# A change to a kernel

A Trainium2 kernel in raw Bass. Each change is traced through the code before it is run; then its result is given, and at the end why.

## The inputs

From the reference program:

~~~python
D_MODEL = 2048
BATCH = 1
SEQ = 256
DEPTH = 1
DEC_BATCH = 8
DEC_SEQ = 4
PAST_LEN = 2048
PAGE_SIZE = 128
CONV_WIDTH = D_MODEL // 2
CONV_K = 3
POOL_WIDTH = D_MODEL // 2
POOL_WINDOWS = (2, 4, 8, 16)
N_POOL_GROUPS = 4
POOL_GROUP = POOL_WIDTH // N_POOL_GROUPS
POOL_STATE = 15
CHUNK = 128
GMLP_WIDTH = D_MODEL // 2
GMLP_HEAD = 128
GMLP_HEADS = GMLP_WIDTH // GMLP_HEAD
N_BRANCH = 3
IN_COLS = 3 * CONV_WIDTH + POOL_WIDTH + 2 * GMLP_WIDTH + N_BRANCH * D_MODEL
N_GROUPS_MOE = 4
EXP_PER_GROUP = 4
N_EXPERTS = N_GROUPS_MOE * EXP_PER_GROUP
TOP_K = 2
D_FF_EXPERT = D_MODEL // 4
EPS = 1e-6
kernel_name = 'hybrid_conv_pool_gmlp_hmoe_step'
_drawn_inputs = setup_inputs
def setup_inputs(seed: int = 0) -> dict:
    key = jax.random.key(seed)
    ks = jax.random.split(key, 32)
    f32 = jnp.float32
    def nrm(k, shape, scale=1.0):
        return jax.random.normal(k, shape, f32) * scale
    D = D_MODEL
    return {
        'x_prompt': nrm(ks[0], (BATCH, SEQ, D)),
        'x_sample': nrm(ks[1], (DEC_BATCH, DEC_SEQ, D)),
        'c_prompt': nrm(ks[2], (BATCH, D)),
        'c_sample': nrm(ks[3], (DEC_BATCH, D)),
        'state_conv': nrm(ks[4], (DEPTH, DEC_BATCH, CONV_K - 1, CONV_WIDTH)),
        'state_pool': nrm(ks[5], (DEPTH, DEC_BATCH, POOL_STATE, POOL_WIDTH)),
        'w_ada': nrm(ks[6], (DEPTH, D, 6 * D), 0.2 * D ** -0.5),
        'b_ada': nrm(ks[7], (DEPTH, 6 * D), 0.01),
        'g_norm1': 1.0 + nrm(ks[8], (DEPTH, D), 0.05),
        'w_in': nrm(ks[9], (DEPTH, D, IN_COLS), D ** -0.5),
        'conv_w': nrm(ks[10], (DEPTH, CONV_K, CONV_WIDTH), CONV_K ** -0.5),
        'pool_w': nrm(ks[11], (DEPTH, N_POOL_GROUPS, POOL_GROUP, POOL_GROUP), POOL_GROUP ** -0.5),
        'pool_scale': 1.0 + nrm(ks[12], (DEPTH, POOL_WIDTH), 0.1),
        'g_v': 1.0 + nrm(ks[13], (DEPTH, GMLP_WIDTH), 0.05),
        'w_s': nrm(ks[14], (DEPTH, GMLP_HEADS, CHUNK, CHUNK), CHUNK ** -0.5),
        'b_s': 1.0 + nrm(ks[15], (DEPTH, GMLP_HEADS, CHUNK), 0.1),
        'w_br': nrm(ks[16], (DEPTH, N_BRANCH, CONV_WIDTH, D), CONV_WIDTH ** -0.5),
        'w_o': nrm(ks[17], (DEPTH, D, D), D ** -0.5),
        'g_norm2': 1.0 + nrm(ks[18], (DEPTH, D), 0.05),
        'w_rg': nrm(ks[19], (DEPTH, D, N_GROUPS_MOE), D ** -0.5),
        'b_rg': nrm(ks[20], (DEPTH, N_GROUPS_MOE), 0.01),
        'w_re': nrm(ks[21], (DEPTH, D, N_EXPERTS), D ** -0.5),
        'b_re': nrm(ks[22], (DEPTH, N_EXPERTS), 0.01),
        'w_gate': nrm(ks[23], (DEPTH, N_EXPERTS, D, D_FF_EXPERT), D ** -0.5),
        'w_up': nrm(ks[24], (DEPTH, N_EXPERTS, D, D_FF_EXPERT), D ** -0.5),
        'w_down': nrm(ks[25], (DEPTH, N_EXPERTS, D_FF_EXPERT, D), D_FF_EXPERT ** -0.5),
        'g_final': 1.0 + nrm(ks[26], (D,), 0.05),
    }
def setup_inputs(seed=0):
    import zlib
    import numpy as np
    out = dict(_drawn_inputs(seed))
    spreads = {}
    factors = {'b_ada': 2.971,
     'pool_scale': 4.403,
     'b_s': 4.389,
     'g_norm2': 4.323,
     'b_rg': 8.0,
     'b_re': 8.0}
    for name, (base, spread) in spreads.items():
        noise = np.random.default_rng([zlib.crc32(name.encode()), seed]).standard_normal(out[name].shape)
        drawn = base * np.exp(spread * noise) if base else spread * noise
        out[name] = __import__('jax').numpy.asarray(drawn.astype(out[name].dtype))
    for name, factor in factors.items():
        out[name] = (out[name] * factor).astype(out[name].dtype)
    return out
~~~

## The kernel

This version passes the check below. Parts that the changes do not touch are left out, as marked.

~~~python
from contextlib import ExitStack
import concourse.bass as bass
from concourse import mybir
from concourse.bass import ds
F32 = mybir.dt.float32
F32R = mybir.dt.float32r
I32 = mybir.dt.int32
ALU = mybir.AluOpType
ACT = mybir.ActivationFunctionType
AX_X = mybir.AxisListType.X
P = 128
D = 2048
KT = D // P
TP = 256
NB, NL = 8, 4
TS = NB * NL
T = TP + TS
TT = [(0, P), (P, P), (TP, TS)]
NSEQ = 1 + NB
W = D // 2
WT = W // P
NPAR = 4
PST = 15
HALF = 8
NSPL = 3
NE, EPG, NG = 16, 4, 4
NR = NG + NE
# ... lines 28 to 34 stand in the diff
SQ_BEFORE = 5
ADA1_BLOCKS = 8
ADA_CHUNKS = 4
MIX_TILES = 48
MIX_RING = 6
# ... lines 40 to 47 left out
SH1, SC1, GT1, SH2, SC2, GT2 = (KT * i for i in range(6))
class Tally:
    def __init__(self, eng, sem):
        self.eng, self.sem, self.n, self.at = eng, sem, 0, None
# ... lines 52 to 56 left out
    def link(self, ins):
        ins.then_inc(self.sem, 1)
        self.after()
    def after(self):
        if self.at is None:
            self.n += 1
            self.eng.wait_ge(self.sem, self.n)
        else:
            self.k += 1
            self.eng.wait_ge(self.sem, self.reg * self.per + (self.at + self.k))
def build(nc, x_in, c_in, conv_in, pool_in, par_in, inv_in, w_ada, w_mix, w_gt, w_br, w_o, pool_w, w_s, b_s,
          w_r, b_r, w_gate, w_up, w_down, y_out, conv_out, pool_out, v_out):
    ctx = ExitStack()
    with ctx:
# ... lines 71 to 73 left out
        def size(shape):
            n = 4
            for s in shape[1:]:
                n *= s
            return n
        def region(off, end, *parts):
            out = []
            for name, shape, dt in parts:
                out.append(at(name, off, shape, dt))
                off += (size(shape) + 31) // 32 * 32
            assert off <= end, (parts[0][0], off, end)
            return out
        UNITS = [(t_, q) for q in range(4) for t_ in range(3)]
        BANK_OF = (2, 3, 4, 5, 6, 7, 4, 5, 6, 7, 2, 3)
# ... lines 88 to 90 left out
        o_h = o_s + 2 * NSPL * HALF * P * 4 + 2 * KB
        o_y = o_h + 2 * KT * T * 4
        o_p = o_y + 3 * KT * T * 4
        o_end = 229344 - base
# ... lines 95 to 98 left out
        dring = [at(f"dring{k}", 8 * KB * k, [P, D]) for k in range(12)]
        wst, = region(48 * KB, 52 * KB, ("wst", [P, WT, P], F32))
        merged, = region(o_m, o_s, ("merged", [P, KT, T], F32))
        o_x = o_m
        zzs, cst, ctmp, pp, pa, pb_, pps0, pps1, pst0, pst1 = region(
# ... lines 104 to 109 left out
        vsq, = region(o_x, o_x + 12 * KB, ("vsq", [P, WT, T], F32))
        vtok, = region(o_x, o_x + 12 * KB, ("vtok", [P, 3, W], F32))
        bd, bs = region(o_x + 12 * KB, o_s, ("bd", [TS, WT, TS], F32), ("bs", [P, WT, P], F32))
        wh, wl = region(o_s, o_h, ("wh", [P, NSPL, HALF, P], F32R), ("wl", [P, NSPL, HALF, P], F32R))
        hh, hl = region(o_h, o_y, ("hh", [P, KT, T], F32R), ("hl", [P, KT, T], F32R))
        mh, ml = region(o_h, o_y, ("mh", [P, KT, T], F32R), ("ml", [P, KT, T], F32R))
        proj, = region(o_y, o_p, ("proj", [P, MIX_TILES, T], F32))
        ysp, = region(o_y, o_p, ("ysp", [P, MIX_TILES, T], F32R))
# ... lines 118 to 131 stand in the diff
            ("w4", [P, 4], F32), ("br", [P, NR], F32), ("valid", [P, 3], F32), ("lg", [P, 3, NR], F32),
# ... lines 133 to 139 stand in the diff
        a1, a2, v_var, v_rs, v_t = region(
            o_q2, o_end, ("a1", [P, KT, NSEQ], F32), ("a2", [P, KT, NSEQ], F32), ("v_var", [P, T], F32),
            ("v_rs", [P, T], F32), ("v_t", [P, T], F32))
# ... lines 143 to 150 stand in the diff
            return tlo_a[0:TS, f0:f0 + n] if f0 < TLO_A else tlo_b[0:TS, f0 - TLO_A:f0 - TLO_A + n]
        print('FREE', o_end - o_q)
        bank = [ctx.enter_context(nc.psum_tensor(f"bank{k}", [P, 512], F32)) for k in range(8)]
        def sem(name):
            return ctx.enter_context(nc.semaphore(name))
        x_loaded, c_loaded, par_loaded, mixpar_loaded, x1_loaded = (
            sem(n) for n in ("x_loaded", "c_loaded", "par_loaded", "mixpar_loaded", "x1_loaded"))
        slot_loaded = [sem(f"slot_loaded{k}") for k in range(12)]
        mix_loaded = [sem(f"mix_loaded{k}") for k in range(MIX_RING)]
        br_loaded = sem("br_loaded")
        ada_loaded = [sem("ada_loaded0"), sem("ada_loaded1")]
        pps_loaded = [sem("pps_loaded0"), sem("pps_loaded1")]
        stores = sem("stores")
        pst_stored = [sem("pst_stored0"), sem("pst_stored1")]
        v_stored, conv_stored = sem("v_stored"), sem("conv_stored")
        w_used = sem("w_used")
        ada_used = sem("ada_used")
        ada_sel = sem("ada_sel")
        sums_done, pool_mm, vtr_done, mix_mm = (sem(n) for n in ("sums_done", "pool_mm", "vtr_done", "mix_mm"))
        logit_sums, logits_done, htr_done, rank_done = (sem(n) for n in ("logit_sums", "logits_done", "htr_done", "rank_done"))
        gath_done, tr_done, st_done, scat_done, moe_used = (
            sem(n) for n in ("gath_done", "tr_done", "st_done", "scat_done", "moe_used"))
        sq_ready, std_ready, part_ready, hh_ready, hi_ready = (
            sem(n) for n in ("sq_ready", "std_ready", "part_ready", "hh_ready", "hi_ready"))
        hp_ready = sem("hp_ready")
# ... lines 176 to 190 stand in the diff
        def mix_unit(it, k):
            if k >= 2 * MIX_RING:
                it, k = it + 1, k - 2 * MIX_RING
            s, h = k // 2, k % 2
            return (mixw[s][:, HALF * h:HALF * (h + 1), :], mix_loaded[s], it * 16 + 16, it * (2 * MIX_RING) + k, k % NSPL)
# ... lines 196 to 205 left out
                v, k = v + 1, k - 6
            s, h = k // 2, k % 2
            return (mixw[s][:, HALF * h:HALF * (h + 1), :], mix_loaded[s], v * 16 + 16 * (MIX_IT + KT + 1),
                    v * 6 + (WO_BASE + k), k % NSPL)
        def mix_then_gates(it, k):
# ... lines 211 to 217 stand in the diff
        @block.sync
        def _(sp):
            sp.dma_start(xa[:], x_in).then_inc(x_loaded, 16)
            sp.dma_start(cT[:], c_in).then_inc(c_loaded, 16)
            sp.dma_start(par[:], par_in).then_inc(par_loaded, 16)
# ... lines 223 to 229 left out
            with sp.Fori(0, 3) as it:
                for k in range(8):
                    sp.wait_ge(ada_used, it * 8 + (k + 1))
                    sp.dma_start(ring8[k][:], ada_src(ds(it + (1 + 4 * (k // 4)), 1), k % 4))\
# ... lines 234 to 249 left out
            with sp.Fori(1, MIX_IT) as it:
                for k in range(MIX_RING):
                    sp.wait_ge(lo_ready, it * 12 + (2 * k + 2 - 12))
                    sp.dma_start(mixw[k][:], w_mix[ds(it * MIX_RING + k, 1)].rearrange("a p k c -> p (a k) c"))\
                        .then_inc(mix_loaded[k], 16)
            def gate_load(ot, n, at_value):
                sp.wait_ge(lo_ready, at_value)
                sp.dma_start(mixw[n][:], w_gt[ds(ot * 3 + n, 1)].rearrange("a p k c -> p (a k) c"))\
                    .then_inc(mix_loaded[n], 16)
            def br_load(ot):
                sp.wait_ge(lo_ready, ot * GATE_HALVES + MIX_HALVES)
                sp.dma_start(brw[:], w_br[ds(ot, 1)].rearrange("a p k c -> p (a k) c")).then_inc(br_loaded, 16)
            def ada_load(ot, j):
                sp.wait_ge(ada_used, ot * 4 + (32 + j - 1))
                sp.dma_start(adaw[j % 2][:], ada_src(ds(ot + ADA1_BLOCKS, 1), j))\
# ... lines 265 to 301 left out
            sp.wait_ge(merged_ready, KT + 1)
# ... lines 303 to 314 left out
            with sp.Fori(1, NE) as n:
                for c in range(12):
                    sp.wait_ge(moe_used, n * 12 + (c + 1 - 12))
                    expert_load(n, c)
            sp.wait_ge(rounds_ready, 1)
            rounds = sp.value_load(rnd[0:1, 0:1], min_val=1, max_val=-(-T // CAP))
            with sp.If(rounds > 1):
                with sp.Fori(1, rounds) as r:
                    with sp.Fori(0, NE) as n:
                        for c in range(12):
                            sp.wait_ge(moe_used, r * (12 * NE) + n * 12 + (c + 1 - 12))
                            expert_load(n, c)
            for q in range(4):
                sp.wait_ge(y_ready, q + 1)
# ... lines 329 to 336 left out
        def _(gp):
# ... lines 338 to 357 left out
            select(bd[:], [[0, WT], [1, TS]], 0, -1, ALU.is_ge, 0.0).then_inc(masked, 1)
# ... lines 359 to 364 left out
            for f in range(WT):
# ... lines 366 to 383 left out
                gp.tensor_tensor(yl, bg, yh.bitcast(F32), ALU.subtract).then_inc(ya_ready, 1)
# ... lines 385 to 411 left out
                chain.link(gp.tensor_tensor(p_t[:, 0:TP], mean[:, 16:NPP], pp[:, 16:NPP], ALU.subtract))
                gp.tensor_tensor(p_s, mean_s[:, :, 16:20], ps_[:, :, 16:20], ALU.subtract).then_inc(d_ready, 1)
# ... lines 414 to 419 left out
            for f in range(WT):
# ... lines 421 to 424 left out
                gp.tensor_tensor(ysp[:, 4 * f + 2, :], proj[:, 4 * f + 2, :],
                                 ysp[:, 4 * f + 3, :].bitcast(F32), ALU.subtract).then_inc(ybs_ready, 1)
            gp.wait_ge(v_stored, 16)
            gp.wait_ge(vtr_done, 6)
            for f in range(WT):
# ... lines 430 to 432 left out
                gp.tensor_tensor(ysp[:, 5 * WT + f, :], proj[:, 5 * WT + f, :],
                                 ysp[:, 4 * WT + f, :].bitcast(F32), ALU.subtract).then_inc(ycs_ready, 1)
            gp.wait_ge(ada_sel, ADA1_BLOCKS + KT + 1)
# ... lines 436 to 443 left out
            gp.tensor_tensor(hs, hs, v_rs[:, TP:T].unsqueeze(1).broadcast_to([P, KT, TS]), ALU.mult)\
                .then_inc(hs_ready, 1)
            hs4 = hs.rearrange("p f (b l) -> p f b l", l=NL)
            gp.wait_ge(hs_ready, 1)
            gp.tensor_tensor(hs4, hs4, mod[:, SH2:SH2 + KT, 1:NSEQ].unsqueeze(3).broadcast_to([P, KT, NB, NL]),
                             ALU.add).then_inc(hs_ready, 1)
# ... lines 450 to 466 stand in the diff
            for f in range(3, KT, 4):
                chain.link(gp.tensor_scalar(h2[:, f, :], x1[:, f, :], par[:, C_GF + f:C_GF + f + 1], 0.0, ALU.mult, ALU.add))
            gp.wait_ge(rs_ready, 2)
            for f in range(3, KT, 4):
                gp.tensor_tensor(h2[:, f, :], h2[:, f, :], v_rs[:], ALU.mult).then_inc(yp_ready, 1)
        @block.scalar
        def _(act):
            act.sem_inc(tile_saved, MIX_RING)
            act.sem_inc(sig_ready, 3)
            for s in from_one["scalar"]:
                act.sem_inc(s, 1)
            def split_hi(unit):
# ... lines 479 to 481 left out
                act.activation(wh[:, b], src, ACT.Copy).then_inc(hi_ready, 1)
# ... lines 483 to 485 left out
            def save_part(n):
                act.wait_ge(ada_used, n * 4 + 4)
                act.wait_ge(ada_sel, n + 1)
                act.activation(part[:], bank[6][:], ACT.Copy).then_inc(part_ready, 1)
# ... lines 490 to 499 left out
            for q in range(4):
# ... lines 501 to 504 left out
                act.activation(hh[:, 4 * q:4 * q + 4, :], xa[:, 4 * q:4 * q + 4, :], ACT.Copy).then_inc(hh_ready, 1)
            for k in range(NSPL):
                split_hi(mix_unit(0, k))
            def mix_step(it, s, unit):
                split_hi(unit(it, 2 * s + 3))
                act.wait_ge(w_used, it * 12 + (2 * s + 2 + NSPL))
                act.activation(proj[:, ds(it * MIX_RING + s, 1), :].rearrange("p a t -> p (a t)"),
                               bank[s][:, 0:T], ACT.Copy).then_inc(tile_saved, 1)
# ... lines 513 to 516 left out
            def save_vtok(u):
                tt, half_ = u // 2, u % 2
                n = TT[tt][1]
# ... lines 520 to 522 left out
            for s in range(MIX_RING):
                mix_step(MIX_IT - 1, s, mix_then_gates)
                if s == 0:
                    for f in range(WT):
                        act.wait_ge(pool_mm, f + 1)
                        act.activation(proj[:, 4 * f + 2, :], bank[6 + f % 2][:, 0:T], ACT.Copy,
# ... lines 529 to 538 left out
            def merged_heads(q):
                act.wait_ge(merged_ready, 4 * q + 4 + 1)
                act.activation(mh[:, 4 * q:4 * q + 4, :], merged[:, 4 * q:4 * q + 4, :], ACT.Copy).then_inc(mh_ready, 1)
            def gates_step(ot, unit):
                for n in range(3):
                    split_hi(unit(ot, 2 * n + 3))
                    act.wait_ge(w_used, ot * GATE_HALVES + (MIX_HALVES + 2 * n + 2 + NSPL))
                    act.wait_ge(merged_ready, ot + 1)
# ... lines 547 to 563 left out
            for f in range(KT):
                act.wait_ge(h_ready, 4 + f + 1)
                act.activation(h2[:, f, 0:TP], h2[:, f, 0:TP], ACT.Identity, bias=mod[:, SH2 + f, 0:1])\
                    .then_inc(hp_ready, 1)
            act.wait_ge(logit_sums, 1)
            act.activation(lgp[:], bank[1][:, 0:T], ACT.Copy).then_inc(lgp_ready, 1)
            def take(u):
                t_, q = UNITS[u]
                n = TT[t_][1]
                act.wait_ge(htr_done, u + 1)
                b = bank[BANK_OF[u]]
                if u not in BY_GPSIMD:
                    last = act.activation(thi[0:n, t_, 512 * q:512 * q + 512], b[0:n, :], ACT.Copy)
                else:
# ... lines 578 to 584 stand in the diff
            act.wait_ge(exp_in, 1)
            act.activation(sc[:, :, 31:36], sc[:, :, 26:31], ACT.Exp).then_inc(exp_ready, 1)
            for u in range(8, 12):
                take(u)
            def experts(i):
                for q in range(4):
                    act.wait_ge(gath_done, i * 8 + (2 * q + 1) + 1)
                    act.activation(xg[:, 4 * q:4 * q + 2, :],
                                   bank[4].rearrange("p (a n) -> p a n", a=2) if q % 2 == 0 else
                                   bank[6].rearrange("p (a n) -> p a n", a=2), ACT.Copy).then_inc(xg_a, 1)
                for e in range(EPG):
                    m1 = i * EPG + (e + 1)
                    act.wait_ge(moe_used, m1 * 12 - 4)
                    act.wait_ge(tr_done, i * EPG + e + 1)
                    act.activation(gus[:], bank[0][:], ACT.Copy).then_inc(gu_saved, 1)
                    act.wait_ge(st_done, m1 + 1)
                    act.activation(sT[e % 2][:], bank[0][:, 0:T], ACT.Copy).then_inc(st_ready, 1)
                    act.wait_ge(tr_done, m1 + 1)
                    act.wait_ge(hid_ready, i * EPG + e + 1)
# ... lines 604 to 610 stand in the diff
                with act.Fori(0, NG) as g:
                    experts(r * NG + g)
            for j in range(8):
                act.wait_ge(acc_ready, rounds * (8 * NE) + (j + 2))
                for f in (j, 8 + j):
# ... lines 616 to 618 left out
        def _(dve):
            chain = Tally(dve, dch)
            dve.sem_inc(x1_ready, 3)
            for s in from_one["vector"]:
                dve.sem_inc(s, 1)
            def tt(out, a, b, op):
                return dve.tensor_tensor(out, a, b, op)
            def split_lo(unit):
                src, _, _, u, b = unit
                dve.wait_ge(hi_ready, u + 1)
                tt(wl[:, b], src, wh[:, b].bitcast(F32), ALU.subtract).then_inc(lo_ready, 1)
# ... lines 630 to 638 left out
            def seqs(ap):
                return ap[:, 1:NSEQ].unsqueeze(2).broadcast_to([P, NB, NL])
            def save_mod(n, chunk):
                dve.wait_ge(ada_sel, n + 1 + 1)
                bias = par[:, ds(chunk, 4)].unsqueeze(2).broadcast_to([P, 4, NSEQ])
                tt(mod[:, ds(chunk, 4), :], bank[7][:, 0:4 * NSEQ].rearrange("p (c s) -> p c s", s=NSEQ), bias, ALU.add)\
                    .then_inc(mod_ready, 1)
            def scales(a, first, g, k0, n):
                chain.link(dve.scalar_tensor_tensor(
                    a[:, k0:k0 + n, :], mod[:, first + k0:first + k0 + n, :], 1.0,
                    par[:, g + k0:g + k0 + n].unsqueeze(2).broadcast_to([P, n, NSEQ]), ALU.add, ALU.mult))
            def modulate(x, a, shift, q):
                sl = slice(4 * q, 4 * q + 4)
                def seqs4(ap):
                    return ap[:, :, 1:NSEQ].unsqueeze(3).broadcast_to([P, 4, NB, NL])
# ... lines 654 to 659 left out
            rsqrt(bank[0][:, 0:T], D, 1)
            chain.link(tt(xa[:], xa[:], v_rs[:].unsqueeze(1).broadcast_to([P, KT, T]), ALU.mult))
            dve.wait_ge(par_loaded, 48)
            for q in range(4):
                save_mod(2 * q, SH1 + 4 * q)
                save_mod(2 * q + 1, SC1 + 4 * q)
                dve.wait_ge(mod_ready, 2 * q + 3)
# ... lines 667 to 670 left out
                tt(hl[:, sl, :], xa[:, sl, :], hh[:, sl, :].bitcast(F32), ALU.subtract).then_inc(hl_ready, 1)
# ... lines 672 to 700 left out
            def merged_rests(q):
                dve.wait_ge(mh_ready, q + 1)
                sl = slice(4 * q, 4 * q + 4)
                tt(ml[:, sl, :], merged[:, sl, :], mh[:, sl, :].bitcast(F32), ALU.subtract).then_inc(ml_ready, 1)
            def gates_step(ot, unit):
# ... lines 706 to 724 left out
                tt(dst, dst, gt[:, 0, :], ALU.add).then_inc(merged_ready, 1)
# ... lines 726 to 731 left out
            def save_x1(v, s):
                o1 = ds(v * 3 + s, 1)
                gate1 = mod[:, ds(v * 3 + (GT1 + s), 1), :].rearrange("p a s -> p (a s)")
# ... lines 735 to 738 left out
                chain.link(tt(smp(v_t[:, 0:TS]), smp(bank[s][:, TP:T]), seqs(gate1), ALU.mult))
                tt(dst[:, TP:T], dst[:, TP:T], v_t[:, 0:TS], ALU.add).then_inc(x1_ready, 1)
# ... lines 741 to 756 left out
            chain.link(tt(h2[:, :, TP:T].rearrange("p f (b l) -> p f b l", l=NL),
                          x1[:, :, TP:T].rearrange("p f (b l) -> p f b l", l=NL),
                          a2[:, :, 1:NSEQ].unsqueeze(3).broadcast_to([P, KT, NB, NL]), ALU.mult))
            dve.wait_ge(sums_done, 3)
            rsqrt(bank[2][:, 0:T], D, 3)
            dve.sem_inc(rs_ready, 1)
            for f in range(KT):
                dve.scalar_tensor_tensor(h2[:, f, 0:TP], x1[:, f, 0:TP], a2[:, f, 0:1], v_rs[:, 0:TP], ALU.mult,
                                         ALU.mult).then_inc(h_ready, 1)
            def rest(u):
# ... lines 767 to 778 stand in the diff
            for t_, (_, n) in enumerate(TT):
                last = tt(lg[0:n, t_, :], bank[0][0:n, 32 * t_:32 * t_ + NR], br[0:n, :], ALU.add)
            chain.link(last)
            def col(a, n=1):
                return sc[:, :, a:a + n]
            def wide(ap, n):
                return ap.broadcast_to([P, 3, n])
            def reduce(out, src, op):
                chain.link(dve.tensor_reduce(out, src, AX_X, op))
            def top_of(src, m, eq, one, w):
                reduce(col(m), src, ALU.max)
                chain.link(tt(col(eq, 4), src, wide(col(m), 4), ALU.is_equal))
                chain.link(tt(col(eq, 4), col(eq, 4), w4[:].unsqueeze(1).broadcast_to([P, 3, 4]), ALU.mult))
# ... lines 792 to 795 left out
            chain.link(tt(col(26, 4), lg[:, :, 0:4], wide(col(G_MAX), 4), ALU.subtract))
            by_group = mk[:].rearrange("p t (g j) -> p t g j", g=NG)
            def spread(dst, four):
                dve_ = dst.rearrange("p t (g j) -> p t g j", g=NG)
                return tt(dve_, col(OHG, 4).unsqueeze(3).broadcast_to([P, 3, NG, EPG]),
                          four.unsqueeze(2).broadcast_to([P, 3, NG, EPG]), ALU.mult)
            chain.link(tt(by_group, lg[:, :, 4:20].rearrange("p t (g j) -> p t g j", g=NG),
                          col(OHG, 4).unsqueeze(3).broadcast_to([P, 3, NG, EPG]), ALU.mult))
# ... lines 804 to 807 left out
            tt(col(30), col(M2), col(M1), ALU.subtract).then_inc(exp_in, 1)
# ... lines 809 to 820 left out
            chain.link(tt(col(OHG, 4), col(OHG, 4), valid[:].unsqueeze(2).broadcast_to([P, 3, 4]), ALU.mult))
            spread(mk[:], col(OH1, 4)).then_inc(mk_ready, 1)
# ... lines 823 to 825 left out
            chain.link(dve.scalar_tensor_tensor(rk[:, :, 0:NE], bank[1][:, 0:3 * NE].rearrange("p (t e) -> p t e", e=NE),
                                                1.0, mk[:], ALU.add, ALU.mult))
            chain.link(dve.tensor_scalar(rk[:, :, 0:NE], rk[:, :, 0:NE], -1.0, None, ALU.add))
            dve.tensor_scalar(rk[:, :, NE:NE + EPG], rk[:, :, 0:EPG], -float(CAP), None, ALU.add)
            def one_hot(four):
                tt(oh[:].rearrange("p t (e c) -> p t e c", e=EPG),
                   iota[:].unsqueeze(1).unsqueeze(1).broadcast_to([P, 3, EPG, CAP]),
                   rk[:, :, four].unsqueeze(3).broadcast_to([P, 3, EPG, CAP]), ALU.is_equal).then_inc(oh_ready, 1)
            one_hot(slice(0, EPG))
            chain.link(dve.tensor_reduce(sc[:, 0, 8:8 + NE], bank[1][:, 64:64 + 3 * NE].rearrange(
                "p (t e) -> p e t", e=NE), AX_X, ALU.add))
            dve.tensor_scalar(sc[:, 0, 1:6], iota[:, 0:5], float(CAP), None, ALU.mult)
            chain.link(dve.tensor_reduce(sc[:, 0, 0:1], sc[:, 0, 8:8 + NE], AX_X, ALU.max))
            chain.link(tt(sc[:, 0, 1:6], sc[:, 0, 0:1].broadcast_to([P, 5]), sc[:, 0, 1:6], ALU.is_gt))
            chain.link(dve.tensor_reduce(sc[:, 0, 6:7], sc[:, 0, 1:6], AX_X, ALU.add))
            dve.tensor_copy(rnd[:, 0:1], sc[:, 0, 6:7]).then_inc(rounds_ready, 1)
            for u in range(8, 12):
                rest(u)
            def save_scat(j, total):
                dve.wait_ge(scat_done, total + (j + 1))
                b = 4 + 2 * (j % 2)
                for h in range(2):
                    last = tt(smp(scaled[:, j % 2, h, :]), smp(bank[b + h][:, TP:T]), seqs(mod[:, GT2 + 8 * h + j, :]), ALU.mult)
# ... lines 849 to 854 left out
                tt(x1[:].rearrange("p (h j) t -> p h j t", h=2)[:, :, j, TP:T],
                   x1[:].rearrange("p (h j) t -> p h j t", h=2)[:, :, j, TP:T], scaled[:, j % 2], ALU.add).then_inc(acc_ready, 1)
            def experts(i, g):
                chain.loop(i, 8 * EPG)
                four = ds(g * EPG, EPG)
                dve.wait_ge(oh_ready, i + 1)
                dve.wait_ge(st_done, i * EPG + 1)
                tt(gc[:], oh[:].bitcast(F32).rearrange("p t (e c) -> p t e c", e=EPG),
                   cb[:, :, four].unsqueeze(3).broadcast_to([P, 3, EPG, CAP]), ALU.mult).then_inc(gc_ready, 1)
                for q in range(4):
# ... lines 865 to 889 stand in the diff
            for j in range(8):
                save_scat(j, rounds * (8 * NE))
            dve.wait_ge(sums_done, 4)
            rsqrt(bank[0][:, 0:T], D, 4)
            dve.sem_inc(rs_ready, 1)
            for q in range(4):
# ... lines 896 to 898 left out
                last.then_inc(y_ready, 1)
        @block.tensor
        def _(pe):
            pe.sem_inc(w_used, NSPL)
            for s in from_one["tensor"]:
                pe.sem_inc(s, 1)
            mm = pe.matmul
            def sums(src, n, b, q_of):
                for f in range(n):
# ... lines 908 to 910 left out
                    last = mm(bank[b][:, 0:T], ones[:], src[:, f, :], start=f == 0, stop=f == n - 1)
                last.then_inc(sums_done, 1)
            sums.quarter = 0
            def ada_chunk(buf, j, loaded, value):
                pe.wait_ge(loaded, value)
                for q in range(4):
                    last = mm(bank[6][32 * q:32 * q + 32, :], cT[:, 4 * j + q, :], buf[:, q, :], start=j == 0,
                              stop=j == ADA_CHUNKS - 1, tile_position=(0, 32 * q))
                last.then_inc(ada_used, 1)
            def ada_select(n):
                pe.wait_ge(part_ready, n + 1 + 1)
                pe.wait_ge(mod_ready, n + 1)
                for c in range(4):
                    last = mm(bank[7][:, NSEQ * c:NSEQ * c + NSEQ], part[:, P * c:P * c + P], sel[:, 0:NSEQ], start=True, stop=True)
                last.then_inc(ada_sel, 1)
# ... lines 926 to 928 left out
            with pe.Fori(0, ADA1_BLOCKS // 2) as it:
                for b in range(2):
                    n = it * 2 + b
                    pe.wait_ge(part_ready, n + 1)
# ... lines 933 to 935 left out
            def half(unit, b, hi, lo, first, start, stop):
                _, _, _, u, s = unit
                pe.wait_ge(lo_ready, u + 1)
                for k in range(HALF):
                    out = bank[b][:, 0:T]
                    mm(out, wh[:, s, k, :], hi[:, first + k, :], start=start and k == 0, stop=False)
                    mm(out, wh[:, s, k, :], lo[:, first + k, :], start=False, stop=False)
                    last = mm(out, wl[:, s, k, :], hi[:, first + k, :], start=False, stop=stop and k == HALF - 1)
# ... lines 944 to 956 left out
            def vtr(u):
                tt, half_ = u // 2, u % 2
                c0, n = TT[tt]
# ... lines 960 to 988 left out
            for h in range(WT):
# ... lines 990 to 996 left out
                mm(b[:, TP:T], vtok[0:TS, 2, P * h:P * h + P], bd[:, h, :], start=True, stop=True).then_inc(mix_mm, 1)
# ... lines 998 to 1003 left out
            def gates_step(ot):
                for n in range(3):
                    pe.wait_ge(sig_ready, ot * 3 + (n + 1))
                    tile(gate_unit, ot, 2 * n, n, hh, hl)
                    if n == 0:
                        pe.wait_ge(part_ready, ot + ADA1_BLOCKS + 1)
# ... lines 1010 to 1013 left out
                pe.wait_ge(merged_ready, ot + 1)
# ... lines 1015 to 1031 left out
            mm(bank[2][:, 0:T], ones[:], sqs[:], start=True, stop=False)
            pe.wait_ge(sq15_ready, 1)
            mm(bank[2][:, 0:T], ones[:], lgp[:], start=False, stop=True).then_inc(sums_done, 1)
            def logits(q):
                for c in range(4):
                    pe.wait_ge(hp_ready, 4 + 4 * q + c + 1)
                    last = mm(bank[1][32 * c:32 * c + 32, 0:T], wr[:, 4 * q + c, :], h2[:, 4 * q + c, :], start=q == 0,
                              stop=q == 3, tile_position=(0, 32 * c))
                if q == 3:
                    last.then_inc(logit_sums, 1)
            def pieces_read(n):
                pe.wait_ge(thi_ready, n)
                pe.wait_ge(tlo_ready, sum(u not in BY_GPSIMD for u in range(n)))
            def turn(units):
                for u in units:
                    t_, q = UNITS[u]
                    c0, n = TT[t_]
                    if u >= 6:
                        pieces_read(BANK_OF[:u].index(BANK_OF[u]) + 1)
                    for f in range(4):
                        last = mm(bank[BANK_OF[u]][0:n, P * f:P * f + P], h2[:, 4 * q + f, c0:c0 + n], ident[:],
# ... lines 1053 to 1059 left out
            for t_, (c0, n) in enumerate(TT):
                last = mm(bank[0][0:n, 32 * t_:32 * t_ + NR], lgp[:, c0:c0 + n], sel[:], start=True, stop=True)
            last.then_inc(logits_done, 1)
            turn(range(1, 10))
            pe.wait_ge(mk_ready, 1)
            marks = mk[:].rearrange("p t e -> p (t e)")
            mm(bank[1][:, 0:3 * NE], tri[:], marks, start=True, stop=False)
            mm(bank[1][:, NE:3 * NE].rearrange("p (t e) -> p t e", e=NE), ones[:],
               mk[:, 0:1, :].broadcast_to([P, 2, NE]), start=False, stop=False)
            mm(bank[1][:, 2 * NE:3 * NE], ones[:], mk[:, 1, :], start=False, stop=True)
            mm(bank[1][:, 64:64 + 3 * NE], ones[:], marks, start=True, stop=True).then_inc(rank_done, 1)
            turn((10, 11))
            def scatter(j, e_before, total):
                b = 4 + 2 * (j % 2)
# ... lines 1074 to 1081 stand in the diff
                pe.wait_ge(acc_ready, i * (8 * EPG) + 1)
                def gather(dp):
                    b = 4 + dp % 4
                    if dp >= 4:
                        pe.wait_ge(xg_d if dp % 2 else xg_a, i * 4 + (dp // 2 - 1))
                    for d in range(2):
                        f0 = P * (2 * dp + d)
                        for t_, (_, n) in enumerate(TT):
                            mm(bank[b][:, 256 * d:256 * d + 256], thi[0:n, t_, f0:f0 + P], oh[0:n, t_, :],
                               start=t_ == 0, stop=False)
                            last = mm(bank[b][:, 256 * d:256 * d + 256], rest_rows(t_, f0, P), oh[0:n, t_, :],
                                      start=False, stop=t_ == 2)
                    last.then_inc(gath_done, 1)
                for dp in range(4):
                    if dp == 2:
                        pieces_read(10)
                    gather(dp)
                for e in range(EPG):
                    m = i * EPG + e
                    slots = slice(CAP * e, CAP * e + CAP)
# ... lines 1102 to 1107 stand in the diff
                        gate, up = ring8[(2 * c + 3) % 12], ring8[(2 * c + 4) % 12]
                        if e == 0:
                            pe.wait_ge(xg_a, i * 4 + (c + 1))
                            pe.wait_ge(xg_d, i * 4 + (c + 1))
                        for k in range(4):
                            kt = 4 * c + k
                            a = mm(bank[0][0:CAP, :], xg[:, kt, slots], gate[:, k, :], start=kt == 0, stop=kt == KT - 1,
                                   tile_position=(0, 0))
                            b = mm(bank[0][CAP:2 * CAP, :], xg[:, kt, slots], up[:, k, :], start=kt == 0,
                                   stop=kt == KT - 1, tile_position=(0, CAP))
                        a.then_inc(moe_used, 1)
                        b.then_inc(moe_used, 1)
                        if c == 0 and e == 0:
                            pieces_read(12)
                            pe.wait_ge(tlp_ready, 2 * len(BY_GPSIMD) + 1)
                            for dp in range(4, 8):
                                gather(dp)
                        if c == 1:
# ... lines 1126 to 1133 stand in the diff
                        scatter(j, e + 1, m * 8)
# ... lines 1135 to 1143 stand in the diff
                    for j in (6, 7):
                        scatter(j, e + 1, m * 8)
                    pe.wait_ge(hid_ready, m + 1 + 1)
                    for c in range(FT):
                        k = (c + 11) % 12
                        pe.wait_ge(slot_loaded[k], m * 16 + (16 + slot_uses(k)))
                        for b in range(2):
                            for h in range(2):
                                last = mm(bank[2 + b][CAP * h:CAP * h + CAP, :], hid[:, c, :],
                                          dring[k][:, 1024 * h + 512 * b:1024 * h + 512 * b + 512], start=c == 0,
                                          stop=c == FT - 1, tile_position=(0, CAP * h))
                        last.then_inc(moe_used, 1)
            pieces_read(8)
            pe.wait_ge(tlp_ready, 6)
            pe.wait_ge(rounds_ready, 1)
            rounds = pe.value_load(rnd[0:1, 0:1], min_val=1, max_val=-(-T // CAP))
# ... lines 1160 to 1167 stand in the diff
                if j >= 3:
                    pe.wait_ge(sqs_ready, j - 3 + 2)
                    last = mm(bank[0][:, 0:T], ones[:], sq4[:, j - 3, :], start=j == 3, stop=j == 10)
            last.then_inc(sums_done, 1)
def kernel(x_prompt, x_sample, c_prompt, c_sample, state_conv, state_pool, w_ada, b_ada, g_norm1, w_in,
# ... lines 1173 to 1186 left out
    x = np.concatenate([x_prompt.reshape(TP, D), x_sample.reshape(TS, D)]).T
    c = np.pad(np.concatenate([c_prompt, c_sample]).T, ((0, 0), (0, 32 - NSEQ)))
# ... lines 1189 to 1194 left out
    inv = np.broadcast_to(inv, (P, NPAR, 16))
# ... lines 1196 to 1209 left out
    outs = {"y": (P, KT, T), "conv_state": (P, WT, 1 + NB, 2), "pool_state": (WT, P, (1 + NB) * PST), "v": (P, WT, TS)}
# ... lines 1211 to 1215 left out
    y = got["out_y"].transpose(2, 1, 0).reshape(T, D)
# ... lines 1217 to 1219 left out
    return (y[:TP].reshape(1, TP, D), y[TP:].reshape(NB, NL, D), conv[:1][None], pool[:1][None], conv[1:][None],
            pool[1:][None], v)
~~~

## The check

Each version is built for the chip and then run in the instruction-level simulator with its race detector on. The run must end, and the outputs must be finite and agree with the reference within bounds. A version can fail by a data race, a semaphore race, a deadlock, NaN or inf, wrong values, a read of memory that it has not written, or a refusal by the build. The simulator fills memory that was never written with NaN and refuses most reads of bytes that still belong to an earlier tile.

## Change 1, to the kernel above

~~~diff
--- before.py
+++ after.py
@@ -28,7 +28,7 @@
 FF = D // 4
 FT = FF // P
 CAP = 64
-TLO_A = 1280
+TLO_A = 1536
 EPS = 1e-6
 BIG = 3.0e38
 KB = 1024
@@ -118,14 +118,13 @@
         xa, sq1 = region(o_y, o_p, ("xa", [P, KT, T], F32), ("sq1", [P, KT, T], F32))
         x1, = region(o_y, o_p, ("x1", [P, KT, T], F32))
         h2, = region(o_y + 2 * KT * T * 4, o_p, ("h2", [P, KT, T], F32))
-        thi, ye, sT0, sT1, tlo_a = region(
-            o_h, o_y, ("thi", [P, 3, D], F32R), ("ye", [P, D // 2], F32), ("sT0", [P, T], F32), ("sT1", [P, T], F32),
+        thi, yhi, sT0, tlo_a = region(
+            o_h, o_y, ("thi", [P, 3, D], F32R), ("yhi", [P, D // 2], F32R), ("sT0", [P, T], F32R),
             ("tlo_a", [P, TLO_A], F32R))
         sq4, = region(o_h, o_y, ("sq4", [P, KT, T], F32))
         tlo, gus = region(o_y + KT * T * 4, o_y + 2 * KT * T * 4, ("tlo", [P, 2, D], F32R), ("gus", [P, FF], F32))
         xg, hid, sg = region(o_y + 2 * KT * T * 4, o_p, ("xg", [P, KT, EPG * CAP], F32), ("hid", [P, FT, CAP], F32),
                              ("sg", [P, FT, CAP], F32))
-        sT = [sT0, sT1]
         lasting = (
             ("wr", [P, KT, 32], F32), ("mod", [P, 6 * KT, NSEQ], F32), ("par", [P, N_PAR], F32), ("ident", [P, P], F32),
             ("ones", [P, P], F32), ("tri", [P, P], F32), ("iota", [P, CAP], F32), ("sel", [P, NR], F32),
@@ -133,7 +132,10 @@
             ("mk", [P, 3, NE], F32), ("cb", [P, 3, NE], F32), ("rk", [P, 3, NE + EPG], F32),
             ("sc", [P, 3, 40], F32), ("rnd", [P, 8], I32))
         wr, mod, par, ident, ones, tri, iota, sel, w4, br, valid, lg, mk, cb, rk, sc, rnd = region(o_p, o_end, *lasting)
-        scaled, = region(o_p, o_p + size([P, KT, 32]), ("scaled", [P, 2, 2, TS], F32))
+        scaled, wb = region(o_p, o_p + size([P, KT, 32]), ("scaled", [P, 2, 2, TS], F32),
+                            ("wb", [P, EPG * CAP], F32))
+        sT1, = region(o_p + size([P, KT, 32]), o_p + size([P, KT, 32]) + size([P, SH2, NSEQ]), ("sT1", [P, T], F32R))
+        sT = [sT0, sT1]
         o_q = o_p + sum((size(shape) + 31) // 32 * 32 for _, shape, _ in lasting)
         cT, part = region(o_q, o_end, ("cT", [P, KT, 32], F32), ("part", [P, 512], F32))
         o_q2 = o_q + 4 * KB
@@ -143,8 +145,9 @@
         sig, gt = region(o_q2, o_end, ("sig", [P, 3, T], F32), ("gt", [P, 2, T], F32))
         pw, inv = region(o_q2, o_end, ("pw", [P, NPAR, 2, 2, P], F32), ("inv", [P, NPAR, 16], F32))
         sqs, sqt, lgp = region(o_q, o_q2, ("sqs", [P, T], F32), ("sqt", [P, T], F32), ("lgp", [P, T], F32))
-        oh, gc, tlo_b = region(o_q, o_end, ("oh", [P, 3, EPG * CAP], F32R), ("gc", [P, 3, EPG, CAP], F32),
-                               ("tlo_b", [P, D - TLO_A], F32R))
+        oh, gc, tlo_b, ylo = region(o_q, o_end, ("oh", [P, 3, EPG * CAP], F32R), ("gc", [P, 3, EPG, CAP], F32),
+                                    ("tlo_b", [P, D - TLO_A], F32R), ("ylo", [P, D // 2], F32R))
+        pieces, = region(o_h + size([P, 3, D]), o_y, ("pieces", [P, 2, 512], F32))
         def rest_rows(t_, f0, n):
             if t_ < 2:
                 return tlo[:, t_, f0:f0 + n]
@@ -176,15 +179,16 @@
         tile_saved = sem("tile_saved")
         yb_ready, vtok_a, sig_ready, mh_ready, thi_ready, exp_ready, lgp_ready = (
             sem(n) for n in ("yb_ready", "vtok_a", "sig_ready", "mh_ready", "thi_ready", "exp_ready", "lgp_ready"))
-        xg_a, gu_saved, sg_ready, st_ready, ye_a = (
-            sem(n) for n in ("xg_a", "gu_saved", "sg_ready", "st_ready", "ye_a"))
+        xg_a, gu_saved, sg_ready, st_ready, yhi_ready = (
+            sem(n) for n in ("xg_a", "gu_saved", "sg_ready", "st_ready", "yhi_ready"))
         dch, var_ready, mod_ready, h_ready, hl_ready, lo_ready, rs_ready = (
             sem(n) for n in ("dch", "var_ready", "mod_ready", "h_ready", "hl_ready", "lo_ready", "rs_ready"))
         vn_ready, vtok_d, yc_ready, merged_ready, ml_ready, x1_ready, tlo_ready, sq15_ready = (
             sem(n) for n in ("vn_ready", "vtok_d", "yc_ready", "merged_ready", "ml_ready", "x1_ready", "tlo_ready", "sq15_ready"))
-        exp_in, mk_ready, rounds_ready, oh_ready, gc_ready, xg_d, hid_ready, ye_d, acc_ready, round_ready, y_ready = (
+        exp_in, mk_ready, rounds_ready, oh_ready, gc_ready, xg_d, hid_ready, ylo_ready, acc_ready, round_ready, y_ready = (
             sem(n) for n in ("exp_in", "mk_ready", "rounds_ready", "oh_ready", "gc_ready", "xg_d", "hid_ready",
-                             "ye_d", "acc_ready", "round_ready", "y_ready"))
+                             "ylo_ready", "acc_ready", "round_ready", "y_ready"))
+        wb_done, wb_ready, sgw_ready = sem("wb_done"), sem("wb_ready"), sem("sgw_ready")
         pch, consts, masked, ya_ready, d_ready, ybs_ready, ycs_ready, sqs_ready, hs_ready, tlp_ready, yp_ready = (
             sem(n) for n in ("pch", "consts", "masked", "ya_ready", "d_ready", "ybs_ready", "ycs_ready", "sqs_ready",
                              "hs_ready", "tlp_ready", "yp_ready"))
@@ -211,7 +215,7 @@
             return mix_unit(it, k) if it < MIX_IT - 1 or k < 2 * MIX_RING else gate_unit(0, k - 2 * MIX_RING)
         def gates_then_wo(ot, k):
             return gate_unit(ot, k) if ot < KT - 1 or k < GATE_HALVES else wo_unit(0, k - GATE_HALVES)
-        from_one = {"tensor": (ada_sel, tr_done, gath_done, st_done), "scalar": (part_ready, st_ready, ye_a), "vector": (mod_ready, merged_ready, hid_ready, acc_ready, ye_d)}
+        from_one = {"tensor": (ada_sel, tr_done, gath_done, st_done), "scalar": (part_ready, st_ready), "vector": (mod_ready, merged_ready, hid_ready, acc_ready, ylo_ready)}
         def slot_uses(k):
             return 16 * (ADA1_BLOCKS // 2) if k < 8 else 0
         block = ctx.enter_context(nc.Block())
@@ -450,17 +454,14 @@
             for k, u in enumerate(BY_GPSIMD):
                 t_, q = UNITS[u]
                 n = TT[t_][1]
-                piece = ye[0:n, 512 * (k % 2):512 * (k % 2) + 512]
+                piece = pieces[0:n, k % 2, :]
                 gp.wait_ge(thi_ready, u + 1)
                 gp.tensor_copy(thi[0:n, t_, 512 * q:512 * q + 512], piece).then_inc(tlp_ready, 1)
                 gp.wait_ge(tlp_ready, 2 * k + 1)
-                for f in (0, 256):
-                    f0 = 512 * q + f
-                    last = gp.tensor_tensor(rest_rows(t_, f0, 256), piece[:, f:f + 256],
-                                            thi[0:n, t_, f0:f0 + 256].bitcast(F32), ALU.subtract)
-                last.then_inc(tlp_ready, 1)
+                gp.tensor_tensor(rest_rows(t_, 512 * q, 512), piece, thi[0:n, t_, 512 * q:512 * q + 512].bitcast(F32),
+                                 ALU.subtract).then_inc(tlp_ready, 1)
             gp.wait_ge(tlp_ready, 2 * len(BY_GPSIMD))
-            gp.memset(ye[:], 0.0).then_inc(tlp_ready, 1)
+            gp.memset(yhi[:].bitcast(F32), 0.0).then_inc(tlp_ready, 1)
             for j in range(8):
                 gp.wait_ge(sq_ready, SQ_BEFORE + 2 * j + 2)
                 gp.tensor_tensor(sq4[:, j, :], sq4[:, j, :], sq4[:, 8 + j, :], ALU.add).then_inc(sqs_ready, 1)
@@ -578,7 +579,7 @@
                     k = BY_GPSIMD.index(u)
                     if k >= 2:
                         act.wait_ge(tlp_ready, 2 * k - 2)
-                    last = act.activation(ye[0:n, 512 * (k % 2):512 * (k % 2) + 512], b[0:n, :], ACT.Copy)
+                    last = act.activation(pieces[0:n, k % 2, :], b[0:n, :], ACT.Copy)
                 last.then_inc(thi_ready, 1)
             for u in range(8):
                 take(u)
@@ -604,7 +605,8 @@
                     act.activation(sg[:], bank[1].rearrange("p (f c) -> p f c", f=FT)[:, :, 0:CAP], ACT.Silu)\
                         .then_inc(sg_ready, 1)
                     act.wait_ge(moe_used, m1 * 12)
-                    act.activation(ye[:, 0:512], bank[2][:], ACT.Copy).then_inc(ye_a, 1)
+                    for b in range(2):
+                        act.activation(yhi[:, 512 * b:512 * b + 512], bank[2 + b][:], ACT.Copy).then_inc(yhi_ready, 1)
             act.wait_ge(rounds_ready, 1)
             rounds = act.value_load(rnd[0:1, 0:1], min_val=1, max_val=-(-T // CAP))
             with act.Fori(0, rounds) as r:
@@ -767,12 +769,10 @@
                 t_, q = UNITS[u]
                 n = TT[t_][1]
                 dve.wait_ge(thi_ready, u + 1)
-                for f in (0, 256):
-                    f0 = 512 * q + f
-                    last = tt(rest_rows(t_, f0, 256), bank[BANK_OF[u]][0:n, f:f + 256],
-                              thi[0:n, t_, f0:f0 + 256].bitcast(F32), ALU.subtract)
-                last.then_inc(tlo_ready, 1)
-            dve.memset(sT[1][:], 0.0)
+                tt(rest_rows(t_, 512 * q, 512), bank[BANK_OF[u]][0:n, :], thi[0:n, t_, 512 * q:512 * q + 512].bitcast(F32),
+                   ALU.subtract).then_inc(tlo_ready, 1)
+            dve.memset(ylo[:].bitcast(F32), 0.0)
+            dve.memset(sT[1][:].bitcast(F32), 0.0)
             chain.link(dve.memset(lg[:], 0.0))
             rest(1)
             dve.wait_ge(logits_done, 1)
@@ -865,25 +865,36 @@
                     dve.wait_ge(gath_done, i * 8 + (2 * q + 2) + 1)
                     dve.tensor_copy(xg[:, 4 * q + 2:4 * q + 4, :],
                                     bank[5 if q % 2 == 0 else 7].rearrange("p (a n) -> p a n", a=2)).then_inc(xg_d, 1)
+                dve.wait_ge(wb_done, i + 1)
+                dve.tensor_copy(wb[:], bank[1][:, 0:EPG * CAP]).then_inc(wb_ready, 1)
                 for e in range(EPG):
                     m1 = i * EPG + (e + 1)
                     for j in range(6):
                         save_scat(j, i * (8 * EPG) + 8 * e)
-                    if e == EPG - 1:
-                        dve.wait_ge(gc_ready, i + 1)
-                        one_hot(ds(g * EPG + EPG, EPG))
+                    if e == 0:
+                        dve.wait_ge(wb_ready, i + 1)
                     dve.wait_ge(sg_ready, m1)
+                    tt(sg[:], sg[:], wb[:, CAP * e:CAP * e + CAP].unsqueeze(1).broadcast_to([P, FT, CAP]), ALU.mult)\
+                        .then_inc(sgw_ready, 1)
+                    dve.wait_ge(sgw_ready, m1)
                     tt(hid[:], sg[:], bank[1].rearrange("p (f c) -> p f c", f=FT)[:, :, CAP:2 * CAP], ALU.mult)\
                         .then_inc(hid_ready, 1)
                     for j in (6, 7):
                         save_scat(j, i * (8 * EPG) + 8 * e)
-                    dve.wait_ge(moe_used, m1 * 12)
-                    dve.tensor_copy(ye[:, 512:1024], bank[3][:]).then_inc(ye_d, 1)
+                    if e == EPG - 1:
+                        dve.wait_ge(gc_ready, i + 1)
+                        dve.wait_ge(st_done, m1 + 1)
+                        one_hot(ds(g * EPG + EPG, EPG))
+                    for b in range(2):
+                        dve.wait_ge(yhi_ready, i * (2 * EPG) + (2 * e + b + 1))
+                        tt(ylo[:, 512 * b:512 * b + 512], bank[2 + b][:], yhi[:, 512 * b:512 * b + 512].bitcast(F32),
+                           ALU.subtract).then_inc(ylo_ready, 1)
             dve.wait_ge(rounds_ready, 1)
             rounds = dve.value_load(rnd[0:1, 0:1], min_val=1, max_val=-(-T // CAP))
             with dve.Fori(0, rounds) as r:
                 with dve.Fori(0, NG) as g:
                     experts(r * NG + g, g)
+                dve.wait_ge(oh_ready, r * NG + (NG + 1))
                 dve.tensor_scalar(rk[:], rk[:], -float(CAP), None, ALU.add).then_inc(round_ready, 1)
                 dve.wait_ge(round_ready, r + 1)
             chain.loop(rounds, 8 * EPG * NG)
@@ -1074,8 +1085,9 @@
                 pe.wait_ge(acc_ready, total + max(j - 1, 0) + 1)
                 for h in range(2):
                     rows = slice(64 * h, 64 * h + 64)
-                    last = mm(bank[b + h][:, 0:T], ye[rows, P * j:P * j + P], sT[e_before % 2][rows, :], start=True,
-                              stop=True, tile_position=(64 * h, 0))
+                    for part_, y in enumerate((yhi, ylo)):
+                        last = mm(bank[b + h][:, 0:T], y[rows, P * j:P * j + P], sT[e_before % 2][rows, :],
+                                  start=part_ == 0, stop=part_ == 1, tile_position=(64 * h, 0))
                 last.then_inc(scat_done, 1)
             def experts(i):
                 pe.wait_ge(oh_ready, i + 1)
@@ -1102,6 +1114,10 @@
                     pe.wait_ge(st_ready, m + 1)
                     if e == 0:
                         pe.wait_ge(gc_ready, i + 1)
+                        for t_, (_, n) in enumerate(TT):
+                            last = mm(bank[1][:, 0:EPG * CAP], ones[0:n, :], gc[0:n, t_].rearrange("p e c -> p (e c)"),
+                                      start=t_ == 0, stop=t_ == 2)
+                        last.then_inc(wb_done, 1)
                     for c in range(4):
                         pe.wait_ge(slot_loaded[(2 * c + 3) % 12], m * 16 + (16 + slot_uses((2 * c + 3) % 12)))
                         pe.wait_ge(slot_loaded[(2 * c + 4) % 12], m * 16 + (16 + slot_uses((2 * c + 4) % 12)))
@@ -1126,8 +1142,7 @@
                             if e == 0:
                                 pe.wait_ge(xg_a, i * 4 + 4)
                                 pe.wait_ge(xg_d, i * 4 + 4)
-                            pe.wait_ge(ye_a, m + 1)
-                            pe.wait_ge(ye_d, m + 1)
+                            pe.wait_ge(ylo_ready, 2 * m + 1)
                         if c > 0:
                             scatter(c - 1, e + 1, m * 8)
                     for j in (3, 4, 5):
@@ -1135,9 +1150,11 @@
                     pe.wait_ge(gu_saved, m + 1)
                     for t_, (c0, n) in enumerate(TT):
                         for h in range(2):
-                            last = mm(bank[0][CAP * h:CAP * h + CAP, c0:c0 + n], gc[0:n, t_, e], ident[0:n, 0:n],
+                            last = mm(bank[0][CAP * h:CAP * h + CAP, c0:c0 + n], oh[0:n, t_, slots].bitcast(F32), ident[0:n, 0:n],
                                       start=True, stop=True, tile_position=(0, CAP * h))
                     last.then_inc(st_done, 1)
+                    if e == 0:
+                        pe.wait_ge(wb_ready, i + 1)
                     for f in range(FT):
                         last = mm(bank[1][:, P * f:P * f + P], gus[:, P * f:P * f + P], ident[:], start=True, stop=True)
                     last.then_inc(tr_done, 1)
@@ -1160,8 +1177,7 @@
             with pe.Fori(0, rounds) as r:
                 with pe.Fori(0, NG) as g:
                     experts(r * NG + g)
-            pe.wait_ge(ye_a, rounds * NE + 1)
-            pe.wait_ge(ye_d, rounds * NE + 1)
+            pe.wait_ge(ylo_ready, rounds * (2 * NE) + 1)
             for j in range(11):
                 if j < 8:
                     scatter(j, NE - 1, rounds * (8 * NE))
~~~

### Trace

1. Hunks in order.
 - `TLO_A` goes 1280 → 1536.
 - In the o_h region, `ye` becomes `yhi` (F32R), `sT0` becomes F32R, `sT1` leaves, and `tlo_a` grows and moves.
 - `wb` joins `scaled` over `wr`. `sT1` is laid over the start of `mod`.
 - `ylo` is added after `tlo_b`. `pieces` aliases the bytes of `yhi`.
 - Semaphores: `ye_a`/`ye_d` become `yhi_ready`/`ylo_ready`; `wb_done`, `wb_ready` and `sgw_ready` are new; `from_one` keeps only `ylo_ready` of the pair.
 - The gpsimd and vector rest subtractions become one 512-wide op each. The memsets become `yhi`, `ylo`, `sT[1]`.
 - ACT saves banks 2 and 3 into `yhi`. DVE copies `wb`, scales `sg`, moves `one_hot`, writes `ylo`, and gains an `oh_ready` wait per round.
 - PE scatters twice per bank, forms `wb` sums in bank 1, and transposes `oh` instead of `gc`.

2. Space in o_h..o_y: 2·16·288·4 = 36864 B. Parts: thi 24576, yhi 4096, sT0 1152, tlo_a 6144, sum 35968. It fits, with 896 B spare.

3. Space over `wr`: 16·32·4 = 2048 B. scaled is 512 and wb 1024, sum 1536. `sT1` has 48·9·4 = 1728 B and needs 1152, so it fits.

4. Space from o_q: oh 3072, gc 3072, tlo_b 512·4 = 2048, ylo 4096, sum 12288. N_PAR and base are not printed, but the `pw`/`inv` region starts at o_q + 4096 and takes 8192 + 256 under the same `o_end`. So at least 12544 B are present.

5. Does any row piece straddle the two `tlo` halves? For t_=2, f0 is 0, 512, 1024, 1536. Unit 8 (q=2) ends at 1536, inside `tlo_a`. Unit 11 has f0=1536, which takes `tlo_b[0:512]`. Gather pieces of 128 do not straddle either.

6. Does `sT1` overwrite live modulation? It covers 288 floats, that is chunks 0..31 (SH1, SC1). Later readers name SH2, GT2 and, before that, GT1 = 32..47. The DVE memset comes after norm 2, `h_ready` and the sums; SH1/SC1 serve the first norm, a full pass of matmuls earlier. Some early readers are in lines left out, but the later uses printed are disjoint.

7. Does the `ylo` memset hit live data? Its bytes o_q+8192..12288 earlier held the tail of v_t (7552..8704), gt and pw. v_t was last used in the chained `rsqrt(bank[2]...)`, while v_rs (6400..7552) is outside `ylo`. Nothing live is lost. At the end `rsqrt(bank[0]..., 4)` writes v_t again after `sums_done` 4, which PE posts after all the scatters; matmuls complete in order.

8. `pieces` and `yhi` share bytes. The gpsimd memset of `yhi` follows `gp.wait_ge(tlp_ready, 2 * len(BY_GPSIMD))`, so the pieces are consumed. PE waits `tlp_ready` 2·len+1 at c=0, e=0 before the first scatter at c=1. ACT's first `yhi` write waits moe_used 12, behind that PE wait.

9. The first scatter, m=0, reads sT[(0+1)%2] = sT1, plus yhi and ylo, all zeroed. The DVE memsets precede `chain.link(dve.memset(lg...))` and hence oh_ready, which PE waits on. ylo_ready starts at 1, and PE waits 2·0+1. It passes properly.

10. The y handshake. After expert m, ACT has posted yhi_ready 2(m+1). DVE waits `i * (2 * EPG) + (2 * e + b + 1)`: m=0 gives 1, 2; m=5 (i=1, e=1) gives 11, 12; m=15 gives 31, 32. DVE reads bank 2 after ACT has read it, while ACT may read bank 3, so the banks differ. ylo_ready becomes 1+2(m+1); PE at the next expert waits 2(m+1)+1 before reading y, and its down matmuls into banks 2 and 3 come later. The end waits rounds·32+1, which agrees.

11. The removed DVE wait on `moe_used` m1·12: does anything lose its guard? ACT still has that wait, and `yhi_ready` carries it to DVE. For rewriting yhi: ACT needs moe_used of expert m+1, posted after PE's ylo_ready wait, so both DVE's read and the old scatters are over.

12. Bank 1 in the new sums. PE writes columns 0..255 at e=0 after gc_ready i+1. For i=0 the rank readers are earlier DVE ops in the FIFO, chained. For i>0 the previous silu and hid reads are covered by the wait `hid_ready, m + 1 + 1`. DVE copies after wb_done i+1; PE waits wb_ready i+1 before the transposes overwrite bank 1. ACT touches bank 1 only after tr_done.

13. Can the `wb` copy deadlock? DVE first needs gathers up to gath_done i·8+9, issued by PE at c=0, after the wb matmuls. Those need st_ready (already posted) and gc_ready (posted by DVE before its xg copies). PE's scatters from c=3 on need save_scat, which DVE reaches after the copy. There is no cycle.

14. Is `wb` the right weight? The sum over tokens of gc[token, e, c] against ones puts each slot's weight on all 128 partitions. `sg` times wb[CAP·e..] broadcasts over FT, so hid is weighted and sT must be unweighted: the transpose now reads `oh[0:n, t_, slots]`, shape [n, 64], as before. Unmarked tokens have rk = -1 and match no slot. Empty slots get 0.

15. sg in place: silu of the next expert waits for hid_ready of this one. sgw_ready counts one per expert, equal to m1, from 0. wb is rewritten only after the last sgw wait.

16. Is `oh` now read longer than it is protected? The st matmuls of all four experts read it. `one_hot` waits `gc_ready, i + 1` and `st_done, m1 + 1`; st_done starts at 1, so at i=0 the value 5 means four transposes finished. Gathers are earlier on PE. The st_done wait comes after hid, which already follows st, so nothing can stick. PE's next group waits oh_ready, posted without needing it.

17. Round end: oh_ready is 1 at start and 4 more per round, so after r=0 it is 5 = 0·4+5. The rk subtraction is then ordered after the read in `one_hot`. Chain links per expert stay 8, so `8 * EPG` holds.

18. Operands: both scatter operands are F32R, 64 rows at partition 0 or 64. The two row tiles go to banks b and b+1, avoiding the shared-bank collision that the Trainium skill (PSUM page) gives for different row tiles. start on the first part and stop on the second form one group per bank. The DVE subtractions take one PSUM input. The transposes bitcast to F32 beside `ident` in F32. hi plus lo keeps the value, and 0/1 in sT is exact. The memsets write through an F32 view into F32R tensors; the Trainium skill does not say whether the build minds, and zero is the same in both.

19. Weighing: every count, space and alias traced closes. The riskiest new access is the wb sum in bank 1, closed by `pe.wait_ge(wb_ready, i + 1)`; next is the longer life of `oh`, closed by the st_done wait. What remains is a build rule on F32R memsets or row tiles. The forecast is a pass.

Verdict before the run: it passes the check (chance of passing: 83 in 100).

### Result

The version passed the check.

## Why change 1 passed

A near version failed with a data race:

~~~text
RaceCondition: Single-core race (core 0)
WRITE(rk_134) without proper synchronization with prior op READ(rk_134) which is DVE instruction #1308, but this WRITE is only synchronized with DVE instructions through #1304.
Prior Instruction I-3243 : DVE TensorTensor out=[dt.float32r@oh_154_set:[[768, 128], [1, 768]]] in=[dt.float32@iota_126_set:[[64, 128], [0, 3], [0, 4], [1, 64]], dt.float32@rk_134_set:R[DVE_tmp_3248][[60, 128], [20, 3], [1, 4], [0, 64]]] op=AluOpType.is_equal  update:S[oh_ready]++1
[cut]
~~~

From that version to this one:

~~~diff
--- before.py
+++ after.py
@@ -895,4 +895,5 @@
                 with dve.Fori(0, NG) as g:
                     experts(r * NG + g, g)
+                dve.wait_ge(oh_ready, r * NG + (NG + 1))
                 dve.tensor_scalar(rk[:], rk[:], -float(CAP), None, ALU.add).then_inc(round_ready, 1)
                 dve.wait_ge(round_ready, r + 1)
~~~

The easiest place to break was the moved `one_hot(ds(g * EPG + EPG, EPG))`. It reads `rk`, and after the last group of a round `dve.tensor_scalar(rk[:], rk[:], -float(CAP), ...)` rewrites `rk`.

Before the change, `one_hot` stood ahead of the `hid` product. PE waits on `hid_ready` before its down matmuls, and DVE then waited on `moe_used`. That round trip likely covered the read. Now `one_hot` follows `hid` and `save_scat` 6 and 7. The `yhi_ready` waits after it reach DVE through ACT, `moe_used` and `hid_ready`, which show only work before `one_hot` as finished.

The near version's message names exactly this pair: a READ of `rk` by the `is_equal` TensorTensor (DVE #1308), then a WRITE of `rk` synchronized only through #1304. The sole differing line is `dve.wait_ge(oh_ready, r * NG + (NG + 1))`. `oh_ready` is 1 after the first `one_hot` and gains 4 per round, so 5 at r=0 means that read is complete.

The deciding rule comes from the message: the checker wants a completion wait even between two DVE instructions. Whether this write after read would harm a chip was not run; the Trainium skill's Vector engine page has an unheld next op start earlier and proves only stale read-after-write.

The trace in hindsight. The forecast was right. Step 17 decided it: `oh_ready` is 1 at start, 1+4=5 after r=0, equal to `0·4+5`, and it orders the `rk` subtraction after the read in `one_hot`. It did not name what the old order relied on, and the final ranking put `wb` in bank 1 and the life of `oh` above this place. Step 17's eight chain links per expert rest partly on left-out lines of `save_scat`; step 6's early readers of `mod` do too. The pass settles, for the checker, the doubts about memsets through an F32 view, the F32R row tiles and the `o_q` space.

To carry over. When an instruction on one engine is moved past a cross-engine round trip, check which later wait still proves its reads complete before the same engine rewrites that buffer, above all at the end of a loop.
